# Spreading the HGRN level computation of heads 1 to 3 over the projection matmuls that follow, with the state mix started when the levels are done

A Trainium2 kernel in Tile, reviewed for correctness before it was run.

## The reference

~~~python
import math
import jax
import jax.numpy as jnp
from jax import lax
import numpy as np
D_MODEL = 2048
BATCH = 1
SEQ = 512
DEPTH = 2
GRID_W = 64
CTX_LEN = 256
D_MIX = D_MODEL
NORM_EPS = 1e-6
D_A = D_MIX // 4
A_HEADS = 4
A_HEAD_DIM = D_A // A_HEADS
A_CHUNK = 128
D_B = D_MIX // 4
B_HEADS = 4
B_KEY_DIM = D_B // B_HEADS
B_VAL_DIM = D_B // B_HEADS
B_CHUNK = 64
D_C = D_MIX // 2
C_HEADS = 4
C_HEAD_DIM = D_C // C_HEADS // 2
C_VAL_DIM = 2 * C_HEAD_DIM
Q_BLOCK = 128
ROPE_THETA = 10000.0
ROPE_AXIS_DIM = C_HEAD_DIM // 2
D_IN = 3 * D_A + 5 * D_B + 4 * D_C
kernel_name = 'hybrid_gmlp_hgrn2_diffattn_dit_trunk'
def rms_norm(x, w):
    xf = x.astype(jnp.float32)
    y = xf * lax.rsqrt(jnp.mean(xf * xf, axis=-1, keepdims=True) + NORM_EPS)
    return (y * w.astype(jnp.float32)).astype(x.dtype)
def layer_norm(x, w, b):
    xf = x.astype(jnp.float32)
    mu = jnp.mean(xf, axis=-1, keepdims=True)
    xc = xf - mu
    var = jnp.mean(xc * xc, axis=-1, keepdims=True)
    return (xc * lax.rsqrt(var + NORM_EPS) * w.astype(jnp.float32) + b.astype(jnp.float32)).astype(x.dtype)
def split_columns(p):
    sizes = (D_A, D_A, D_A, D_B, D_B, D_B, D_B, D_B, D_C, D_C, D_C, D_C)
    idx = np.cumsum(sizes)[:-1].tolist()
    return jnp.split(p, idx, axis=-1)
def axial_rope_tables(seq):
    rows = seq // GRID_W
    row_ids = jnp.repeat(jnp.arange(rows, dtype=jnp.float32), GRID_W)
    col_ids = jnp.tile(jnp.arange(GRID_W, dtype=jnp.float32), rows)
    inv = ROPE_THETA ** (-jnp.arange(0, ROPE_AXIS_DIM, 2, dtype=jnp.float32) / ROPE_AXIS_DIM)
    ang_r = row_ids[:, None] * inv[None, :]
    ang_c = col_ids[:, None] * inv[None, :]
    return (jnp.cos(ang_r), jnp.sin(ang_r), jnp.cos(ang_c), jnp.sin(ang_c))
def rope_rotate(x, cos, sin):
    x1, x2 = jnp.split(x.astype(jnp.float32), 2, axis=-1)
    cos = cos[:, None, None, :]
    sin = sin[:, None, None, :]
    return jnp.concatenate([x1 * cos - x2 * sin, x2 * cos + x1 * sin], axis=-1)
def rope_2d(x, tabs):
    cos_r, sin_r, cos_c, sin_c = tabs
    x_row, x_col = jnp.split(x, 2, axis=-1)
    y = jnp.concatenate([rope_rotate(x_row, cos_r, sin_r), rope_rotate(x_col, cos_c, sin_c)], axis=-1)
    return y.astype(x.dtype)
def gmlp_branch(u, v, z, ln_w, ln_b, ws, bs):
    bsz, t, _ = v.shape
    u = jax.nn.gelu(u, approximate=False)
    v = layer_norm(jax.nn.gelu(v, approximate=False), ln_w, ln_b)
    vr = v.reshape(bsz, t // A_CHUNK, A_CHUNK, A_HEADS, A_HEAD_DIM)
    s = jnp.einsum('hts,bnshd->bnthd', ws, vr) + bs.T[None, None, :, :, None]
    s = s.reshape(bsz, t, D_A)
    return u * s * jax.nn.silu(z)
def hgrn_heads(a):
    bsz, t, _ = a.shape
    return a.reshape(bsz, t, B_HEADS, a.shape[-1] // B_HEADS)
def hgrn_gates(a, lb):
    af = a.astype(jnp.float32)
    logf = jnp.logaddexp(jnp.log(lb), jnp.log1p(-lb) + jax.nn.log_sigmoid(af))
    k = (1.0 - lb) * jax.nn.sigmoid(-af)
    return hgrn_heads(k), hgrn_heads(logf)
def hgrn2_chunk_scan(q, k, v, logf, state0):
    bsz, t, h, _ = q.shape
    dv = v.shape[-1]
    n = t // B_CHUNK
    def to_chunks(a):
        return a.astype(jnp.float32).reshape(bsz, n, B_CHUNK, h, a.shape[-1]).transpose(1, 0, 2, 3, 4)
    lower = jnp.tril(jnp.ones((B_CHUNK, B_CHUNK), dtype=bool))[None, :, :, None, None]
    def step(state, inp):
        qc, kc, vc, gc = inp
        b = jnp.cumsum(gc, axis=1)
        o_inter = jnp.einsum('bthk,bhkv->bthv', qc * jnp.exp(b), state)
        decay = jnp.exp(jnp.where(lower, b[:, :, None] - b[:, None, :], -jnp.inf))
        scores = jnp.einsum('bthk,bshk,btshk->bths', qc, kc, decay)
        o_intra = jnp.einsum('bths,bshv->bthv', scores, vc)
        b_last = b[:, -1]
        k_dec = kc * jnp.exp(b_last[:, None] - b)
        new_state = jnp.exp(b_last)[..., None] * state + jnp.einsum('bshk,bshv->bhkv', k_dec, vc)
        return new_state, o_inter + o_intra
    final, out = lax.scan(step, state0, (to_chunks(q), to_chunks(k), to_chunks(v), to_chunks(logf)))
    out = out.transpose(1, 0, 2, 3, 4).reshape(bsz, t, h, dv)
    return final, out
def hgrn_output(o, z, norm_w):
    bsz, t = o.shape[0], o.shape[1]
    o = rms_norm(o.astype(z.dtype), norm_w).reshape(bsz, t, D_B)
    return o * jax.nn.silu(z)
def diff_attend(q, k, v, lam):
    s = jnp.einsum('bqhmd,bkhmd->bhmqk', q * (C_HEAD_DIM ** -0.5), k).astype(jnp.float32)
    p = jax.nn.softmax(s, axis=-1)
    w = p[:, :, 0] - lam * p[:, :, 1]
    return jnp.einsum('bhqk,bkhe->bqhe', w.astype(v.dtype), v)
def diff_output(o, z, subln_w, lam_init):
    bsz, t = o.shape[0], o.shape[1]
    o = (rms_norm(o, subln_w) * (1.0 - lam_init)).reshape(bsz, t, D_C)
    return o * jax.nn.silu(z)
def hybrid_layer(x, xc, c, c_ctx, ada_w, ada_b, norm_w, w_in, g_ln_w, g_ln_b, g_ws, g_bs,
                 lb_fwd, lb_bwd, h_norm_w, lam_params, lam_init, subln_w, w_out, rope, ctx_out):
    bsz, t, _ = x.shape
    shift, scale, gate = jnp.split(jax.nn.silu(c) @ ada_w + ada_b, 3, axis=-1)
    shift_c, scale_c, gate_c = jnp.split(jax.nn.silu(c_ctx) @ ada_w + ada_b, 3, axis=-1)
    h = rms_norm(x, norm_w) * (1.0 + scale[:, None]) + shift[:, None]
    hc = rms_norm(xc, norm_w) * (1.0 + scale_c) + shift_c
    (a_u, a_v, a_z, b_q, b_i, b_ff, b_fb, b_z, c_q, c_k, c_v, c_z) = split_columns(h @ w_in)
    (ac_u, ac_v, ac_z, bc_q, bc_i, bc_ff, bc_fb, bc_z, cc_q, cc_k, cc_v, cc_z) = split_columns(hc @ w_in)
    y_a = gmlp_branch(a_u, a_v, a_z, g_ln_w, g_ln_b, g_ws, g_bs)
    qx, vx = hgrn_heads(jax.nn.silu(b_q)), hgrn_heads(b_i)
    kfx, gfx = hgrn_gates(b_ff, lb_fwd)
    kbx, gbx = hgrn_gates(b_fb, lb_bwd)
    qcx, vcx = hgrn_heads(jax.nn.silu(bc_q)), hgrn_heads(bc_i)
    kfc, gfc = hgrn_gates(bc_ff, lb_fwd)
    kbc, gbc = hgrn_gates(bc_fb, lb_bwd)
    flip = lambda a: jnp.flip(a, axis=1)
    s0 = jnp.zeros((bsz, B_HEADS, B_KEY_DIM, B_VAL_DIM), jnp.float32)
    s_fwd, oc_f = hgrn2_chunk_scan(qcx, kfc, vcx, gfc, s0)
    _, ox_f = hgrn2_chunk_scan(qx, kfx, vx, gfx, s_fwd)
    s_bwd, oc_b = hgrn2_chunk_scan(flip(qcx), flip(kbc), flip(vcx), flip(gbc), s0)
    _, ox_b = hgrn2_chunk_scan(flip(qx), flip(kbx), flip(vx), flip(gbx), s_bwd)
    y_b = hgrn_output(ox_f + flip(ox_b), b_z, h_norm_w)
    lp = lam_params.astype(jnp.float32)
    lam = jnp.exp(jnp.sum(lp[0] * lp[1])) - jnp.exp(jnp.sum(lp[2] * lp[3])) + lam_init
    n_ctx = xc.shape[1]
    q_lat = rope_2d(c_q.reshape(bsz, t, C_HEADS, 2, C_HEAD_DIM), rope)
    k_lat = rope_2d(c_k.reshape(bsz, t, C_HEADS, 2, C_HEAD_DIM), rope)
    v_lat = c_v.reshape(bsz, t, C_HEADS, C_VAL_DIM)
    q_ctx = cc_q.reshape(bsz, n_ctx, C_HEADS, 2, C_HEAD_DIM)
    k_ctx = cc_k.reshape(bsz, n_ctx, C_HEADS, 2, C_HEAD_DIM)
    v_ctx = cc_v.reshape(bsz, n_ctx, C_HEADS, C_VAL_DIM)
    keys = jnp.concatenate([k_lat, k_ctx], axis=1)
    vals = jnp.concatenate([v_lat, v_ctx], axis=1)
    nb = t // Q_BLOCK
    q_blocks = q_lat.reshape(bsz, nb, Q_BLOCK, C_HEADS, 2, C_HEAD_DIM).transpose(1, 0, 2, 3, 4, 5)
    o_blocks = lax.map(lambda qb: diff_attend(qb, keys, vals, lam), q_blocks)
    o_lat = o_blocks.transpose(1, 0, 2, 3, 4).reshape(bsz, t, C_HEADS, C_VAL_DIM)
    y_c = diff_output(o_lat, c_z, subln_w, lam_init)
    y = jnp.concatenate([y_a, y_b, y_c], axis=-1) @ w_out
    x_new = x + gate[:, None] * y
    if ctx_out:
        yc_a = gmlp_branch(ac_u, ac_v, ac_z, g_ln_w, g_ln_b, g_ws, g_bs)
        yc_b = hgrn_output(oc_f + flip(oc_b), bc_z, h_norm_w)
        yc_c = diff_output(diff_attend(q_ctx, k_ctx, v_ctx, lam), cc_z, subln_w, lam_init)
        yc = jnp.concatenate([yc_a, yc_b, yc_c], axis=-1) @ w_out
        xc = xc + gate_c * yc
    return x_new, xc
def setup_inputs(seed: int = 0) -> dict:
    key = jax.random.key(seed)
    ks = jax.random.split(key, 20)
    f32 = jnp.float32
    def nrm(k, shape, s):
        return jax.random.normal(k, shape, f32) * s
    return {
        'x': nrm(ks[0], (BATCH, SEQ, D_MODEL), 1.0),
        'c': nrm(ks[1], (BATCH, D_MODEL), 1.0),
        'ctx': nrm(ks[2], (BATCH, CTX_LEN, D_MODEL), 1.0),
        'c_ctx': nrm(ks[3], (D_MODEL,), 1.0),
        'ada_w': nrm(ks[4], (DEPTH, D_MODEL, 3 * D_MODEL), 0.5 * D_MODEL ** -0.5),
        'ada_b': nrm(ks[5], (DEPTH, 3 * D_MODEL), 0.02),
        'norm_w': 1.0 + nrm(ks[6], (DEPTH, D_MODEL), 0.02),
        'w_in': nrm(ks[7], (DEPTH, D_MODEL, D_IN), D_MODEL ** -0.5),
        'gmlp_ln_w': 1.0 + nrm(ks[8], (DEPTH, D_A), 0.02),
        'gmlp_ln_b': nrm(ks[9], (DEPTH, D_A), 0.02),
        'gmlp_ws': nrm(ks[10], (DEPTH, A_HEADS, A_CHUNK, A_CHUNK), A_CHUNK ** -0.5),
        'gmlp_bs': 1.0 + nrm(ks[11], (DEPTH, A_HEADS, A_CHUNK), 0.02),
        'hgrn_lower_bounds': nrm(ks[12], (2, DEPTH, D_B), 0.1),
        'hgrn_norm_w': 1.0 + nrm(ks[13], (DEPTH, B_VAL_DIM), 0.02),
        'diff_lambda': nrm(ks[14], (DEPTH, 4, C_HEAD_DIM), 0.1),
        'diff_subln_w': 1.0 + nrm(ks[15], (DEPTH, C_VAL_DIM), 0.02),
        'w_out': nrm(ks[16], (DEPTH, D_MIX, D_MODEL), D_MIX ** -0.5),
        'final_norm_w': 1.0 + nrm(ks[17], (D_MODEL,), 0.02),
    }
def reference(x, c, ctx, c_ctx, ada_w, ada_b, norm_w, w_in, gmlp_ln_w, gmlp_ln_b, gmlp_ws, gmlp_bs,
              hgrn_lower_bounds, hgrn_norm_w, diff_lambda, diff_subln_w, w_out, final_norm_w):
    rope = axial_rope_tables(x.shape[1])
    lb_soft = jax.nn.softmax(hgrn_lower_bounds.astype(jnp.float32), axis=1)
    lb_cum = jnp.cumsum(lb_soft, axis=1)
    lb_all = lb_cum - lb_cum[:, :1]
    xc = ctx
    for layer in range(DEPTH):
        lam_init = 0.8 - 0.6 * math.exp(-0.3 * layer)
        x, xc = hybrid_layer(x, xc, c, c_ctx, ada_w[layer], ada_b[layer], norm_w[layer], w_in[layer],
                             gmlp_ln_w[layer], gmlp_ln_b[layer], gmlp_ws[layer], gmlp_bs[layer],
                             lb_all[0, layer], lb_all[1, layer], hgrn_norm_w[layer], diff_lambda[layer],
                             lam_init, diff_subln_w[layer], w_out[layer], rope, layer < DEPTH - 1)
    return rms_norm(x, final_norm_w)
_drawn_inputs = setup_inputs
def setup_inputs(seed=0):
    import zlib
    import numpy as np
    out = dict(_drawn_inputs(seed))
    spreads = {}
    factors = {'norm_w': 8.0,
     'gmlp_ln_w': 8.0,
     'gmlp_ln_b': 8.0,
     'gmlp_bs': 8.0,
     'hgrn_lower_bounds': 64.0,
     'hgrn_norm_w': 64.0,
     'diff_subln_w': 64.0,
     'final_norm_w': 8.27}
    for name, (base, spread) in spreads.items():
        noise = np.random.default_rng([zlib.crc32(name.encode()), seed]).standard_normal(out[name].shape)
        drawn = base * np.exp(spread * noise) if base else spread * noise
        out[name] = jnp.asarray(drawn.astype(out[name].dtype))
    for name, factor in factors.items():
        out[name] = (out[name] * factor).astype(out[name].dtype)
    return out
~~~

## The kernel before

This version passed the check below.

Parts that the change does not touch are left out, as marked.

~~~python
import math
from contextlib import ExitStack
import numpy as np
import concourse.bass as bass
import concourse.tile as tile
from concourse import mybir
from concourse.masks import make_identity
from concourse._compat import with_exitstack
F32 = mybir.dt.float32
F32R = mybir.dt.float32r
U8 = mybir.dt.uint8
BF16 = mybir.dt.bfloat16
AF = mybir.ActivationFunctionType
ALU = mybir.AluOpType
AX = mybir.AxisListType
PSUM = bass.MemoryType.PSUM
DRAM = bass.MemoryType.DRAM
P = 128
D = 2048
KT = D // P
LAT = 512
CTX = 256
T = LAT + CTX
NCH = T // P
NLAT = LAT // P
DEPTH = 2
EPS = 1e-6
SCALE = 128 ** -0.5
LEVELS = 7
MASKS = 5
FWD = (4, 5, 0, 1, 2, 3)
BWD = (5, 4, 3, 2, 1, 0)
COL = dict(au=0, av=4, az=8, bq=12, bi=16, bff=20, bfb=24, bz=28, cq=32, ck=40, cv=48, cz=56)
TOK = (16, 48, 52, 4)
PACK = dict(sel=2, ada_b=96, norm_w=32, hnorm=2, ln_w=8, ln_b=8, subln=4, dlam=8, lbs=16, fnorm=16, masks=MASKS * 32)
# ... lines 36 to 42 left out
):
    nc = tc.nc
    V, S, G = nc.vector, nc.scalar, nc.gpsimd
    cp = ctx.enter_context(tc.tile_pool(name="cp", bufs=1))
    ap = ctx.enter_context(tc.tile_pool(name="ap", bufs=1))
    wp = ctx.enter_context(tc.tile_pool(name="wp", bufs=1))
    gp = ctx.enter_context(tc.tile_pool(name="gp", bufs=1))
    sp = ctx.enter_context(tc.tile_pool(name="sp", bufs=3))
    ps = ctx.enter_context(tc.tile_pool(name="ps", bufs=1, space=PSUM))
    dp = ctx.enter_context(tc.tile_pool(name="dp", bufs=1, space=DRAM))
    uid = [0]
    pinned = [True]
    pinned_pe = [False]
    class PE:
        @staticmethod
        def kept(i):
            if pinned_pe[0]:
                tc.keep_in_program_order(i)
            return i
# ... lines 62 to 74 left out
    BUFS = dict(A6=2, B6=2, C6=2, K3=4, Q3=4, T3=4, WT=2)
    def g6(tag, dt=F32, shape=(P, 2, T)):
        return gp.tile(list(shape), dt, tag=tag, bufs=BUFS[tag], name=nm(tag))
    def g3(tag, dt=F32, shape=(P, T)):
        return gp.tile(list(shape), dt, tag=tag, bufs=BUFS[tag], name=nm(tag))
    def small(tag, shape, dt=F32, bufs=3):
        return sp.tile(list(shape), dt, tag=tag, bufs=bufs, name=nm(tag))
    def p_main(shape=(P, T)):
        return ps.tile(list(shape), F32, tag="pp", bufs=2, name=nm("pp"))
    def p_one(shape):
        return ps.tile(list(shape), F32, tag="a1", bufs=4, name=nm("a1"))
    def chunk_banks(n):
        return [(c, min(c + 4, n), p_one([P, 4, P])) for c in range(0, n, 4)]
    def const(name, shape, dt=F32):
        return cp.tile(list(shape), dt, tag=name, name=name)
# ... lines 90 to 105 left out
    sc = gp.tile([P, KT, 32], F32, tag="acc", bufs=1, name="sc")
# ... lines 107 to 113 left out
    def xslot(i):
        if 8 <= i < 12:
            return g3("Q3")
        if i % 2 == 0:
            xslots.append(g6("A6" if i < 4 else "B6" if i < 8 else "C6"))
        return xslots[-1][:, i % 2, :]
    def square_into(acc, src, a, b, first, eng):
# ... lines 121 to 126 left out
    def rstd_broadcast(acc, rb, lo, hi):
# ... lines 128 to 131 left out
        else:
            both = gp.tile([P, 4 * P], F32, tag="acc", bufs=1, name=nm("acc"))
# ... lines 134 to 196 left out
    def ada_slot(n0):
# ... lines 198 to 206 left out
        return ap.tile([P, 3, 256], F32, tag=tag, bufs=1, name=nm("adaw"))
# ... lines 208 to 231 left out
    def ada_dve(l, nb):
        acc = gp.tile([P, 2, 256], F32, tag="acc", bufs=1, name=nm("acc"))
        for kt in range(KT):
            if kt % 2 == 0:
                wt = wp.tile([P, 2, 256], F32, tag="adas", bufs=2, name=nm("adas"))
# ... lines 237 to 263 left out
    def act_tiles(i):
        hi = ap.tile([P, T], F32R, tag=f"hi{i}", bufs=1, name=nm(f"hi{i}"))
        lo = ap.tile([P, T], F32R, tag=f"lo{i}", bufs=1, name=nm(f"lo{i}"))
        return hi, lo
    def h_tile(l, kt, x, rb, tiles=None, parts=((0, 0, LAT), (1, LAT, T))):
        hi, lo = tiles or act_tiles(kt)
        t = g3("T3")
# ... lines 271 to 283 left out
    def w_split(raw, spare=None):
        if spare == "adas":
            wh, wl = (wp.tile([P, 4, P], F32R, tag="adas", bufs=2, name=nm("ws")) for _ in range(2))
        elif spare:
            wh, wl = (g3(t, F32R, (P, 4, P)) for t in spare)
        else:
            wh = wp.tile([P, 4, P], F32R, tag="wh", bufs=5, name=nm("wh"))
            wl = wp.tile([P, 4, P], F32R, tag="wl", bufs=5, name=nm("wl"))
# ... lines 292 to 295 left out
    def w_quarter(src, g, spare=None):
        raw = wp.tile([P, 4, P], F32, tag="raw", bufs=5, name=nm("raw"))
        load(raw, src[:, 4 * g : 4 * g + 4, :])
        return w_split(raw, spare)
    def tok_weights(src):
        out = []
        for kt in range(KT):
            raw = wp.tile([P, 4, P], F32, tag="raw", bufs=5, name=nm("raw"))
            load(raw.rearrange("p c n -> p (c n)"), src[kt])
            out.append(w_split(raw))
        return out
    class TokGroup:
        def __init__(self, nch):
            self.nch = nch
            self.banks = [p_one([P, 512]) for _ in range(nch - 4)]
            for _ in range(2):
                pair = ps.tile([P, 2, 512], F32, tag="pp", bufs=2, name=nm("pp"))
# ... lines 313 to 339 left out
    def mm_group(pt, wq, acts, g, ks=range(4), only=None):
        wh, wl = wq
        for dst, s in only or pt.ranges():
            shared = pt.host is not None and s.start == LAT
            for k in ks:
                kt = 4 * g + k
                hi, lo = acts[kt]
                for i, (w, a) in enumerate(((wh, hi), (wh, lo), (wl, hi))):
                    PE.matmul(
                        dst,
                        w[:, k, :],
                        a[:, s],
                        start=(kt == 0 and i == 0 and not shared),
                        stop=(kt == KT - 1 and i == 2),
                        skip_group_check=True,
                    )
    yscr = [[dp.tile([P, T], F32, tag=f"y{l}_{j}", name=f"y{l}_{j}") for j in range(12)] for l in range(DEPTH)]
    tscr = [[dp.tile([P, NCH, 512], F32, tag=f"t{l}_{g}", name=f"t{l}_{g}") for g in range(4)] for l in range(DEPTH)]
    xscr = [dp.tile([P, T], F32, tag=f"x1_{j}", name=f"x1_{j}") for j in range(KT)]
# ... lines 359 to 364 left out
    def prepare_rest():
        nonlocal rope_c, rope_s
        rope_c = load_const("rope_c", rope[0], [P, LAT])
        rope_s = load_const("rope_s", rope[1], [P, LAT])
        for l in range(DEPTH):
            lam_init = 0.8 - 0.6 * math.exp(-0.3 * l)
# ... lines 371 to 396 left out
        V.tensor_tensor(lb, e[:, :, 0, :], e[:, :, 1, :], op=ALU.add)
        V.tensor_tensor(lb, lb, e[:, :, 0, :], op=ALU.subtract)
        om = const("oml1", [P, 2, 4])
        V.tensor_scalar(om, lb, -1.0, 1.0, op0=ALU.mult, op1=ALU.add)
        lb_s[1], oml_s[1] = lb, om
    class Proj:
        def __init__(self, width, host=None):
            self.host = host
            if host is not None:
                self.parts = [(p_one([P, LAT]), 0, LAT)]
                if width > LAT:
                    self.parts.append((host.ap[:, T:], LAT, width))
            else:
                t = p_main((P, 2 * LAT))
                self.ap = t
                self.parts = [(t, 0, width)]
        def seg(self, n):
            for t, a, b in self.parts:
                if a < n:
                    e = min(b, n)
                    yield t[:, : e - a], slice(a, e)
        def ranges(self):
            for t, a, b in self.parts:
                for c in range(a, b, 512):
                    e = min(c + 512, b)
                    yield t[:, c - a : e - a], slice(c, e)
        def act(self, dst, func, n, scale=1.0):
            for src, s in self.seg(n):
                if func == AF.Copy:
                    S.copy(dst[:, s], src)
                else:
                    S.activation(dst[:, s], src, func, scale=scale)
        def mul(self, dst, other, n, w=None):
            for src, s in self.seg(n):
                if w is None:
                    V.tensor_tensor(dst[:, s], src, other[:, s], op=ALU.mult)
                else:
                    V.scalar_tensor_tensor(dst[:, s], src, w, other[:, s], op0=ALU.mult, op1=ALU.mult)
    class Layer:
        def __init__(self, l):
            self.l = l
            self.n = T if l < DEPTH - 1 else LAT
            self.nch = self.n // P
    def transpose_all(src, n):
        banks = chunk_banks(n)
        for a, b, pt in banks:
            for c in range(a, b):
                PE.transpose(pt[:, c - a, :], src[:, c * P : (c + 1) * P], ident)
        return banks
    class Hgrn:
        def __init__(self, L, hd):
            self.L, self.hd = L, hd
        def jobs(self):
            h = self.hd
            return [
                (COL["bff"] + h, True, lambda p: self.gate(p, 0)),
                (COL["bfb"] + h, True, lambda p: self.gate(p, 1)),
                (COL["bq"] + h, False, self.query),
                (COL["bz"] + h, False, self.last),
            ]
        def gate(self, p, d):
            l = self.L.l
            if d == 0:
                self.F2 = g6("B6")
                self.K2 = g6("A6")
            f = self.F2[:, 1 - d, :]
            k = self.K2[:, d, :]
            p.act(f, AF.Sigmoid, T)
            p.act(k, AF.Sigmoid, T, scale=-1.0)
            if l > 0:
                om = oml_s[l][:, d, self.hd : self.hd + 1]
                lb = lb_s[l][:, d, self.hd : self.hd + 1]
                V.tensor_scalar(f, f, om, lb, op0=ALU.mult, op1=ALU.add)
                G.tensor_scalar(k, k, om, None, op0=ALU.mult)
        def query(self, p):
            self.silu_query(p)
            for _ in self.levels():
                pass
        def silu_query(self, p):
            sg = g3("T3")
            p.act(sg, AF.Sigmoid, self.L.n)
            self.q = g3("T3")
            p.mul(self.q, sg, self.L.n)
        def levels(self):
            L, q = self.L, self.q
            n, nch = L.n, L.nch
            F2, K2 = self.F2, self.K2
            self.Q2 = Q2 = g6("C6")
            V.tensor_tensor(Q2[:, :, :n], F2[:, :, :n], view(q, 0, [[0, 2], [1, n]]), op=ALU.mult)
            ks = g3("T3")
            G.tensor_tensor(ks[:, :n], K2[:, 0, :n], K2[:, 1, :n], op=ALU.add)
            self.SC = SC = g3("K3", shape=(P, NCH, P))
            compact = SC[:, :nch, 0:32]
            yield
            pt = p_one([P, NCH, 32])
            for c in range(nch):
                for j in range(4):
                    cs = slice(c * P + 32 * j, c * P + 32 * j + 32)
                    PE.matmul(
                        pt[32 * j : 32 * j + 32, c, :],
                        ks[:, cs],
                        q[:, cs],
                        start=True,
                        stop=True,
                        tile_position=(0, 32 * j),
                    )
            V.tensor_tensor(compact, pt[:, :nch, :], view(fold, 0, [[0, nch], [1, 32]]), op=ALU.mult)
            Tb = g6("K3", shape=(P, 2, T // 2))
            tot, stride = F2, T
            other, ostride = Tb, T // 2
            for lv in range(LEVELS):
                m = 1 << lv
                km = g3("T3")
                S.copy(
                    km[:, :n].rearrange("p (j h i) -> p j h i", h=2, i=m),
                    view(K2, 0, [[2 * m, n // (2 * m)], [T + m, 2], [1, m]]),
                )
                yield
                w = max(m, 32)
                pt = p_one([P, NCH, w])
                for c in range(nch):
                    for j in range(P // w):
                        if m < 32:
                            rhs = view(Q2, c * P + 32 * j, [[2 * m, 16 // m], [T + m, 2], [1, m]])
                        else:
                            rhs = view(Q2, (1 - j % 2) * T + c * P + w * (j ^ 1), [[1, w]])
                        PE.matmul(
                            pt[w * j : w * j + w, c, :],
                            km[:, c * P + w * j : c * P + w * j + w],
                            rhs,
                            start=True,
                            stop=True,
                            tile_position=(0, w * j),
                        )
                if m < 32:
                    V.copy_predicated(compact, view(mask_s, lv * 32, [[0, nch], [1, 32]]), pt[:, :nch, :])
                else:
                    for j in range(P // w):
                        S.copy(SC[w * j : w * j + w, :nch, w * (j ^ 1) : w * (j ^ 1) + w], pt[w * j : w * j + w, :nch, :])
                if m == 16:
                    for j in range(1, 4):
                        S.copy(SC[32 * j : 32 * j + 32, :nch, 32 * j : 32 * j + 32], SC[32 * j : 32 * j + 32, :nch, 0:32])
                J, Jq = T // (2 * m), n // (2 * m)
                qv = view(Q2, 0, [[T + m, 2], [2 * m, Jq], [1, m]])
                V.tensor_tensor(qv, qv, view(tot, 1, [[stride - 1, 2], [2, Jq], [0, m]]), op=ALU.mult)
                kf = view(K2, 0, [[2 * m, J], [1, m]])
                G.tensor_tensor(kf, kf, view(tot, stride + 1, [[2, J], [0, m]]), op=ALU.mult)
                kb = view(K2, T + m, [[2 * m, J], [1, m]])
                G.tensor_tensor(kb, kb, view(tot, 0, [[2, J], [0, m]]), op=ALU.mult)
                G.tensor_tensor(
                    view(other, 0, [[ostride, 2], [1, J]]),
                    view(tot, 0, [[stride, 2], [2, J]]),
                    view(tot, 1, [[stride, 2], [2, J]]),
                    op=ALU.mult,
                )
                tot, other = other, tot
                stride, ostride = ostride, stride
            self.tot, self.tstride = tot, stride
            self.Kt = []
            for d in range(2):
                yield
                kt = g3("Q3", shape=(P, NCH, P))
                for a, b, pt in transpose_all(K2[:, d, :], NCH):
                    S.copy(kt[:, a:b, :], pt[:, : b - a, :])
                self.Kt.append(kt)
        def last(self, p):
            self.out_gate(p)
            return self.value
        def value(self):
            self.vt = g3("K3", shape=(P, NCH, P))
            load(self.vt, tscr[self.L.l][0][:, :, self.hd * P : (self.hd + 1) * P])
            self.mix()
            return self.finish
        def mix(self):
            L, vt = self.L, self.vt
            states = []
            for d, order in ((0, FWD), (1, BWD)):
                banks = chunk_banks(NCH)
                pk = lambda c: banks[c // 4][2][:, c % 4, :]
                for c in order[:-1]:
                    PE.matmul(pk(c), self.Kt[d][:, c, :], vt[:, c, :], start=True, stop=True)
                st = g3("Q3", shape=(P, NCH, P))
                for i in range(NCH - 1):
                    c, nx = order[i], order[i + 1]
                    if i == 0:
                        V.tensor_copy(st[:, nx, :], pk(c))
                    else:
                        tt = view(self.tot, (1 - d) * self.tstride + c, [[1, 1]])
                        V.scalar_tensor_tensor(
                            st[:, nx, :], st[:, c, :], tt, pk(c), op0=ALU.mult, op1=ALU.add
                        )
                states.append(st)
            self.o = o = g3("WT", shape=(P, NCH, P))
            ms = small("hms", [P, 8])
            for c in range(L.nch):
                po = p_one([P, P])
                cs = slice(c * P, (c + 1) * P)
                ops = [(self.SC[:, c, :], vt[:, c, :])]
                if c != FWD[0]:
                    ops.append((self.Q2[:, 1, cs], states[0][:, c, :]))
                if c != BWD[0]:
                    ops.append((self.Q2[:, 0, cs], states[1][:, c, :]))
                for i, (a, b) in enumerate(ops):
                    PE.matmul(po, a, b, start=(i == 0), stop=(i == len(ops) - 1))
                V.tensor_copy(o[:, c, :], po)
                junk = small("junk", [P, 256], BF16, bufs=1)
                S.activation(junk[:, :P], po, AF.Square, accum_out=ms[:, c : c + 1])
            nch = L.nch
            V.tensor_scalar(ms[:, :nch], ms[:, :nch], 1.0 / P, EPS, op0=ALU.mult, op1=ALU.add)
            rs = small("hrs", [P, 8])
            G.tensor_tensor(rs[:, :nch], ms[:, :nch], mhalf[:, :nch], op=ALU.pow)
            V.tensor_tensor(o[:, :nch, :], o[:, :nch, :], view(rs, 0, [[1, nch], [0, P]]), op=ALU.mult)
        def out_gate(self, p):
            L = self.L
            n, nch = L.n, L.nch
            sg = g3("T3")
            p.act(sg, AF.Sigmoid, n)
            self.y = g3("WT")
            p.mul(self.y, sg, n, hn_s[L.l][:, 0:1])
        def finish(self):
            L, y = self.L, self.y
            n, nch = L.n, L.nch
            y3 = y.rearrange("p (a b) -> p a b", b=P)
            for a, b, pt in transpose_all(self.o.rearrange("p a b -> p (a b)"), nch):
                V.tensor_tensor(y3[:, a:b, :], y3[:, a:b, :], pt[:, : b - a, :], op=ALU.mult)
            load(yscr[L.l][self.hd][:, :n], y[:, :n])
    class Attn:
        def __init__(self, L, hd):
            self.L, self.hd = L, hd
            self.k, self.q = [None, None], [None, None]
        def jobs(self):
            h = 2 * self.hd
            out = []
            for key, ctxn, fn in (("cz", False, self.out_gate), ("ck", True, self.key), ("cq", False, self.query)):
                for m in range(2):
                    out.append((COL[key] + h + m, ctxn, lambda p, m=m, fn=fn: fn(p, m)))
            return out
        def rotate(self, pt, n, tag):
            p = pt.ap
            sw = g3("T3")
            for a, b in ((0, 32), (32, 0), (64, 96), (96, 64)):
                S.copy(sw[a : a + 32, :LAT], p[b : b + 32, :LAT])
            r = g3("T3")
            V.tensor_tensor(r[:, :LAT], p[:, :LAT], rope_c, op=ALU.mult)
            if n > LAT:
                S.copy(r[:, LAT:n], p[:, LAT:n])
            V.tensor_tensor(sw[:, :LAT], sw[:, :LAT], rope_s, op=ALU.mult)
            V.tensor_tensor(r[:, :LAT], r[:, :LAT], sw[:, :LAT], op=ALU.add)
            hi, lo = g3(tag, F32R), g3(tag, F32R)
            split_into(hi[:, :n], lo[:, :n], r[:, :n])
            return hi, lo
        def key(self, p, m):
            self.k[m] = self.rotate(p, T, "K3")
        def value(self):
            self.vh = g6("A6", F32R, (P, NCH, 2 * P))
            self.vl = g6("A6", F32R, (P, NCH, 2 * P))
# ... lines 653 to 664 left out
        def query(self, p, m):
            self.q[m] = self.rotate(p, self.L.n, "Q3")
            if m == 0:
                self.value()
            if m == 1:
                nq = self.L.nch
                st = [self.scores(0)]
                for qt in range(nq):
                    if qt + 1 < nq:
                        st.append(self.scores(qt + 1))
                    self.mix(qt, *st[qt])
                for mm in range(2):
                    load(yscr[self.L.l][4 + 2 * self.hd + mm][:, : self.L.n], self.g[:, mm, : self.L.n])
        def scores(self, qt):
            l = self.L.l
            k0 = 0 if qt < NLAT else LAT
            nk = T - k0
            c0 = k0 // P
# ... lines 683 to 747 left out
    class Gmlp:
# ... lines 749 to 753 left out
        def jobs(self):
            u, z = (
                [(COL[key] + h, False, lambda p, h=h, fn=fn: fn(p, h)) for h in range(4)]
                for key, fn in (("au", self.up), ("az", self.out_gate))
            )
            return u + z
        def value(self):
            L = self.L
# ... lines 762 to 764 left out
            load(self.cst[:, 0, :], ws[L.l])
            load(self.cst[:, 1, :], bs[L.l].to_broadcast([P, 512]))
            for i, vt in enumerate(self.vt):
                e = min(3, nch - 3 * i)
                load(vt[:, :e, :], tscr[L.l][3][:, 3 * i : 3 * i + e, :])
        def mix(self):
            L = self.L
            l, n, nch = L.l, L.n, L.nch
            mv = small("mv", [P, NCH, 2], bufs=1)
            for c in range(nch):
                st = small("bst", [P, 6])
                V.bn_stats(st, self.vt[c // 3][:, c % 3, :])
                V.bn_aggr(mv[:, c, :], st)
            ve = small("ve", [P, 8], bufs=1)
            V.tensor_scalar(ve[:, :nch], mv[:, :nch, 1], EPS, None, op0=ALU.add)
            rs = small("lrs", [P, 8], bufs=1)
            G.tensor_tensor(rs[:, :nch], ve[:, :nch], mhalf[:, :nch], op=ALU.pow)
            for c in range(nch):
                v = self.vt[c // 3][:, c % 3, :]
                V.tensor_scalar(v, v, mv[:, c, 0:1], rs[:, c : c + 1], op0=ALU.subtract, op1=ALU.mult)
            prs = p_one([P, 512])
            PE.matmul(prs, ones, self.cst[:, 0, :], start=True, stop=True)
            for h in range(4):
                hs = slice(h * P, (h + 1) * P)
                b = self.cst[:, 1, hs]
                V.scalar_tensor_tensor(b, prs[:, hs], lnb_s[l][:, h : h + 1], b, op0=ALU.mult, op1=ALU.add)
            for h in range(4):
                hs = slice(h * P, (h + 1) * P)
                s = g3("Q3", shape=(P, NCH, P))
                for a, b, pt in chunk_banks(nch):
                    for c in range(a, b):
                        PE.matmul(
                            pt[:, c - a, :], self.vt[c // 3][:, c % 3, hs], self.cst[:, 0, hs], start=True, stop=True
                        )
                    V.scalar_tensor_tensor(
                        s[:, a:b, :],
                        pt[:, : b - a, :],
                        lnw_s[l][:, h : h + 1],
                        broadcast6(self.cst[:, 1, hs], b - a),
                        op0=ALU.mult,
                        op1=ALU.add,
                    )
                self.s[h] = s.rearrange("p a b -> p (a b)")
                G.tensor_tensor(self.s[h][:, :n], self.s[h][:, :n], self.u[h][:, :n], op=ALU.mult)
        def up(self, p, h):
            n = self.L.n
            if h == 0:
                pair = g6("B6")
                self.u[:2] = [pair[:, 0, :], pair[:, 1, :]]
            elif h > 1:
                self.u[h] = g3("K3")
            p.act(self.u[h], AF.Gelu, n)
            if h == 0:
                self.value()
            if h == 3:
                self.mix()
        def out_gate(self, p, h):
            n = self.L.n
            sg = g3("T3")
            p.act(sg, AF.Sigmoid, n)
            p.mul(sg, sg, n)
            y = self.s[h]
            V.tensor_tensor(y[:, :n], y[:, :n], sg[:, :n], op=ALU.mult)
            self.y[h] = y
    LEAD = 4
    AHEAD = 2
    AT = (4, 6)
    HEAD = 2
    CH = (1, 2)
    GM = (2, 3)
    TAILM = 2
    LASTW = (None, ("K3", "K3"), ("K3", "K3"), "adas")
    EARLY = 3
    TOKLAST = 4
    TOKFILL = (2, 2, 2, 3)
    LEVEL = 4
    LATE = 10
    TAILK = 2
    PREP = 16
    FILL = dict(Hgrn=8, Attn=7, Gmlp=4, Out=7)
    def advance(fill, n):
        for _ in range(n):
            if next(fill, 0) == 0:
                break
    def run_layer(l, xs, rb, pre, fillers, chain=None, ahead=()):
        L = Layer(l)
        units = [Hgrn(L, h) for h in range(4)] + [Attn(L, h) for h in range(4)]
        units[0].sibling, units[2].sibling = units[1], units[3]
        gm = Gmlp(L)
        units.append(gm)
        owner = [u for u in units for j in u.jobs()]
        jobs = [j for u in units for j in u.jobs()]
        width = lambda j: T if (j[1] or L.n == T) else LAT
        acts = []
        lead = jobs[:LEAD]
        fetch = lambda j: weights(w_in[l, j[0]])
        pts = []
        for i, j in enumerate(lead):
            pts.append(Proj(width(j), host=pts[i - 2] if i >= 2 else None))
        for g in range(4):
            qs = [w_quarter(w_in[l, j[0]], g) for j in lead]
            if chain is not None and g == 0:
                for part in ((0, 0, LAT), (1, LAT, T)):
                    for k in range(4):
                        if part[0] == 0:
                            acts.append(ahead[k] if k < len(ahead) else h_tile(l, k, xs[k], rb, parts=[part]))
                        else:
                            h_tile(l, k, xs[k], rb, acts[k], [part])
                        for i in (2, 3, 0, 1):
                            rng = [(d, c) for d, c in pts[i].ranges() if c.start == part[1]]
                            if rng:
                                mm_group(pts[i], qs[i], acts, g, [k], rng)
                        if part[0] == 0 and k in CH:
                            next(chain, None)
                continue
            for k in range(4):
                kt = 4 * g + k
                pre(kt + AHEAD)
                acts.append(h_tile(l, kt, xs[kt], rb))
                if kt < KT - TAILK:
                    for i in (0, 1, 2, 3) if l == 0 else (2, 3, 0, 1):
                        mm_group(pts[i], qs[i], acts, g, range(k, k + 1))
        for i in (0,2,1,3):
            mm_group(pts[i], qs[i], acts, 3, range(4 - TAILK, 4))
        n = L.n
        def out_act(pos):
            hi, lo = act_tiles(pos)
            if pos < 12:
                raw = g3("T3")
                load(raw[:, :n], yscr[l][pos][:, :n])
            else:
                raw = gm.y[pos - 12]
            split_into(hi[:, :n], lo[:, :n], raw[:, :n])
            return hi, lo
        rest = jobs[LEAD:]
        nxt = tok_weights(w_tok[l, 0])
        u0 = units[0]
        u0.gate(pts[0], 0)
        u0.silu_query(pts[2])
        u0.gate(pts[1], 1)
        u0.out_gate(pts[3])
        lv = u0.levels()
        next(lv)
        at = 0
        pinned[0] = False
        pinned_pe[0] = True
        for i in range(4):
            pt = TokGroup(NCH if i < 3 else L.nch)
            for _ in pt.mm(nxt, acts):
                at += 1
                if at % LEVEL == 0:
                    next(lv, None)
                advance(fillers, TOKFILL[at % 4])
            nxt = tok_weights(w_tok[l, i + 1]) if i < 3 else fetch(rest[0])
            pt.store(tscr[l][i], AF.Copy if i < 3 else AF.Gelu)
        pinned_pe[0] = False
        late = []
        for i, j in enumerate(rest):
            pt = Proj(width(j))
            for g in range(4):
                mm_group(pt, nxt[g], acts, g)
            nxt = fetch(rest[i + 1]) if i + 1 < len(rest) else weights(w_out[l, 0])
            if i == len(rest) - 1:
                outs = [out_act(pos) for pos in range(EARLY)]
            late = [fn() for fn in late if fn is not None]
            late.append(j[2](pt))
            if i == 0:
                if l == 0:
                    prepare_rest()
                late.append(u0.value())
            if i + 2 < len(rest):
                advance(fillers, FILL[type(owner[i + LEAD]).__name__])
        acts = outs + [out_act(pos) for pos in range(EARLY, KT)]
        xslot_reset()
        xs2 = []
        acc = g3("WT")
        def x_load(m):
            x = xslot(m)
            load(x[:, :n], (xT[m] if l == 0 else xscr[m])[:, :n])
            return x
        def x_update(m, x, src, a, b, eng):
            i = 1 if a >= LAT else 0
            V.scalar_tensor_tensor(
                x[:, a:b], src, adaT[l][:, 2 * KT + m, i : i + 1], x[:, a:b], op0=ALU.mult, op1=ALU.add
            )
            if eng is not None:
                square_into(acc, x, a, b, m == 0, eng)
        for m in range(KT - TAILM):
            pt = Proj(n)
            x = x_load(m)
            for g in range(4):
                mm_group(pt, nxt[g], acts, g)
            nxt = weights(w_out[l, m + 1])
            for a, b in ((0, LAT), (LAT, n)):
                if a < b:
                    x_update(m, x, pt.ap[:, a:b], a, b, None)
            square_into(acc, x, 0, n, m == 0, G)
            if l < DEPTH - 1:
                load(xscr[m], x)
            else:
                G.tensor_scalar(x[:, :n], x[:, :n], fn_s[:, m : m + 1], None, op0=ALU.mult)
            advance(fillers, FILL["Out"] if m < KT - 3 else 1000 if m == KT - 3 else 0)
            xs2.append(x)
        last = list(range(KT - TAILM, KT))
        ws_last = [nxt, [w_quarter(w_out[l, KT - 1], g, LASTW[g]) for g in range(4)]][2 - TAILM :]
        xs2 += [x_load(m) for m in last]
        pts = [Proj(n) for m in last]
        rb = g3("WT")
        half = LAT if n > LAT else LAT // 2
        for lo, hi in ((0, half), (half, n)):
            dst = slice(0, hi - lo) if lo == 0 else slice(LAT, LAT + hi - lo)
            steps = [(g, j) for j in range(TAILM) for g in range(4)]
            if lo > 0:
                if l < DEPTH - 1:
                    steps.sort()
                pinned_pe[0] = True
            for at, (g, j) in enumerate(steps):
                if lo > 0 and at in AT:
                    next(chain, None)
                if lo > 0 and at == AT[-1] and l < DEPTH - 1:
                    ahead = [h_tile(l + 1, k, xs2[k], rb, parts=[(0, 0, LAT)]) for k in range(HEAD)]
                mm_group(pts[j], ws_last[j][g], acts, g, only=[(pts[j].ap[:, dst], slice(lo, hi))])
                if g == 3:
                    x_update(last[j], xs2[last[j]], pts[j].ap[:, dst], lo, hi, V)
            pinned_pe[0] = False
            chain = rstd_broadcast(acc, rb, lo, hi)
            next(chain)
        if l == DEPTH - 1:
            for _ in chain:
                pass
            pairs = list(xslots)
            for h, (lo, hi) in enumerate(((0, half), (half, n))):
                for m in range(KT):
                    x = xs2[m]
                    if m in last:
                        V.scalar_tensor_tensor(
                            x[:, lo:hi], x[:, lo:hi], fn_s[:, m : m + 1], rb[:, lo:hi], op0=ALU.mult, op1=ALU.mult
                        )
                    else:
                        eng = G if m % GM[h] == GM[h] - 1 else V
                        eng.tensor_tensor(x[:, lo:hi], x[:, lo:hi], rb[:, lo:hi], op=ALU.mult)
                    if 8 <= m < 12:
# ... lines 1007 to 1016 left out
    for kt in range(KT):
        x = xslot(kt)
        load(x, xT[kt])
        square_into(acc, x, 0, T, kt == 0, V)
        xs.append(x)
    def pre0(i):
        if i < KT:
# ... lines 1024 to 1028 left out
    for _ in rstd_broadcast(acc, rb, 0, T):
        pass
    for i in range(1, AHEAD):
        pre0(i)
    def fill():
        late = None
        for l, b0 in ((0, 16), (1, 0)):
            for b in range(b0, 24):
                steps = ada_dve(l, b)
                for _ in range(LATE):
                    next(steps)
                    yield
                if late is not None:
                    ada_close(*late)
                late = (l, b, (yield from steps))
        ada_close(*late)
    xs, rb, chain, ahead = run_layer(0, xs, rb, pre0, fill())
    run_layer(1, xs, rb, lambda g: None, iter(()), chain, ahead)
def _rope_tables():
    f = np.float32
    rows = LAT // 64
    row_ids = np.repeat(np.arange(rows, dtype=f), 64)
    col_ids = np.tile(np.arange(64, dtype=f), rows)
    inv = (f(10000.0) ** (-np.arange(0, 64, 2, dtype=f) / f(64))).astype(f)
    cos, sin = np.zeros((P, LAT), f), np.zeros((P, LAT), f)
    for base, ids in ((0, row_ids), (64, col_ids)):
        ang = (inv[:, None] * ids[None, :]).astype(f)
# ... lines 1056 to 1104 left out
def kernel(**inputs):
    import concourse.bacc as _bacc
    from concourse.bass_utils import run_bass_kernel_spmd as _run
    nc = _bacc.Bacc("TRN2", target_bir_lowering=False, num_devices=1, dynamic_dma_scratch_size=1024)
    arrays, args = {}, []
    for name, a in _layouts(inputs).items():
        arrays[f"in_{name}_dram"] = a
        args.append(
            nc.dram_tensor(f"in_{name}_dram", a.shape, mybir.dt.from_np(a.dtype), kind="ExternalInput").ap()
        )
    args.append(nc.dram_tensor("out_0_dram", (KT, P, LAT), F32, kind="ExternalOutput").ap())
    with tile.TileContext(nc, schedule_with_timeline_sim=True) as tc:
        trunk(tc, *args)
    r = _run(nc, [arrays], core_ids=[0])
    got = r.results[0]["out_0_dram"]
    return np.ascontiguousarray(got.reshape(D, LAT).T).reshape(1, LAT, D)
~~~

## The change

In the old code, `query` ran all seven decay levels and both key transposes in one burst, so the tensor engine waited on a chain of Vector, GpSimd and Scalar work. The new code returns the `levels()` generator and advances it between weight quarters of the later projections, with tensor-engine work kept in program order. `QUARTER` estimates the time of one quarter and `PACE` the time of one level step, so the dependent chain hides behind dense matmuls. When a head's generator ends, its `value()` (load of v, state scan and output mix) is issued, and `finish` follows one job later.

~~~diff
--- before.py
+++ after.py
@@ -469,10 +469,9 @@
                 V.tensor_scalar(f, f, om, lb, op0=ALU.mult, op1=ALU.add)
                 G.tensor_scalar(k, k, om, None, op0=ALU.mult)
         def query(self, p):
             self.silu_query(p)
-            for _ in self.levels():
-                pass
+            return self, self.levels()
         def silu_query(self, p):
             sg = g3("T3")
             p.act(sg, AF.Sigmoid, self.L.n)
             self.q = g3("T3")
@@ -560,9 +559,8 @@
                     S.copy(kt[:, a:b, :], pt[:, : b - a, :])
                 self.Kt.append(kt)
         def last(self, p):
             self.out_gate(p)
-            return self.value
         def value(self):
             self.vt = g3("K3", shape=(P, NCH, P))
             load(self.vt, tscr[self.L.l][0][:, :, self.hd * P : (self.hd + 1) * P])
             self.mix()
@@ -837,8 +835,10 @@
     EARLY = 3
     TOKLAST = 4
     TOKFILL = (2, 2, 2, 3)
     LEVEL = 4
+    QUARTER = {T: 4.2, LAT: 2.7}
+    PACE = {T: 6.2, LAT: 5.2}
     LATE = 10
     TAILK = 2
     PREP = 16
     FILL = dict(Hgrn=8, Attn=7, Gmlp=4, Out=7)
@@ -917,18 +917,36 @@
                 advance(fillers, TOKFILL[at % 4])
             nxt = tok_weights(w_tok[l, i + 1]) if i < 3 else fetch(rest[0])
             pt.store(tscr[l][i], AF.Copy if i < 3 else AF.Gelu)
         pinned_pe[0] = False
-        late = []
+        late, ready, active, room = [], [], None, 0
         for i, j in enumerate(rest):
             pt = Proj(width(j))
             for g in range(4):
+                pinned_pe[0] = active is not None
                 mm_group(pt, nxt[g], acts, g)
+                if active is not None:
+                    room += QUARTER[width(j)]
+                    if room >= PACE[L.n]:
+                        room -= PACE[L.n]
+                        if next(active[1], 0) == 0:
+                            ready.append(active[0])
+                            active = None
+                pinned_pe[0] = False
             nxt = fetch(rest[i + 1]) if i + 1 < len(rest) else weights(w_out[l, 0])
             if i == len(rest) - 1:
                 outs = [out_act(pos) for pos in range(EARLY)]
             late = [fn() for fn in late if fn is not None]
-            late.append(j[2](pt))
+            got = j[2](pt)
+            if got is not None:
+                if active is not None:
+                    for _ in active[1]:
+                        pass
+                    ready.append(active[0])
+                active, room = got, 0
+                next(active[1])
+            late += [u.value() for u in ready]
+            ready.clear()
             if i == 0:
                 if l == 0:
                     prepare_rest()
                 late.append(u0.value())
~~~

## The check

The check is the build for the chip, then a run in the instruction-level simulator with its race detector on. The run must end, and the outputs must be finite and agree with the reference within bounds. The ways it can end:

A. it passes
B. a data race: two accesses to the same memory (SBUF, PSUM or DRAM) that nothing orders, a PSUM bank conflict among them
C. a semaphore race: a wait that different increments can meet, or an increment or clear that is not ordered with a wait and can change what the wait sees
D. deadlock or hang: instructions wait on each other for ever, whether the build finds the cycle, the simulator stops, or the run times out
E. NaN or inf turns up in an output or on the way
F. wrong values: finite, but they differ from the reference by more than the check allows
G. a read of memory that was never written or still holds another tile's data, or an access out of bounds
H. the build refuses the kernel: no space, an operand or instruction that the hardware rules do not allow, or a check of the builder such as low-precision accumulation
I. the chip stops the program with an error

## The review, before the run

**Generator protocol.** `levels()` yields 1 + 7 + 2 = 10 times. The `next(active[1])` after a query takes the first yield. The paced calls must then take nine more yields and the end, which is ten calls. A yield gives None and the end gives 0, so `next(active[1], 0) == 0` is sound. Since 4.2 < 6.2, no quarter owes two steps.

**When each head becomes ready, layer 0.** Every width is T, so k quarters give floor(4.2k/6.2) steps. k=14 gives 9 and k=15 gives 10. `rest` runs Hgrn1 at i=0..3, Hgrn2 at 4..7, Hgrn3 at 8..11 and Attn0 at 12..17 (cz, cz, ck, ck, cq, cq).
- Hgrn1 starts after i=2 and ends in the third quarter of i=6.
- Hgrn2 starts after i=6 and ends in i=10.
- Hgrn3 starts after i=10 and ends in the third quarter of i=14, which is Attn0's first `ck` job.

**Tag K3, four slots.** A Hgrn head needs three: `SC`, `Tb` and `vt`. `tot` starts as `F2` and swaps seven times, so it ends as `Tb`. `mix` reads it through `view(self.tot, ...)`, so both `SC` and `Tb` live until `mix`.
- Hgrn1 to Hgrn2: `vt` of Hgrn1 is written at the end of i=6, and Hgrn2's `SC` is first written in i=7. `mix` then frees three slots before Hgrn2's `Tb` is needed. Safe.
- Hgrn3 to Attn0: at the end of i=14, `got = j[2](pt)` runs first. That is `key(p, 0)`, whose `rotate(p, T, "K3")` makes `hi, lo = g3(tag, F32R), g3(tag, F32R)` and writes both. Only then does `late += [u.value() for u in ready]` make `self.vt = g3("K3", ...)`.

The four slots then hold `SC`, `Tb`, key hi and key lo, and `vt` is a fifth tile. `SC` and `Tb` are freed only by Hgrn3's `mix`, which multiplies by `vt`. The keys are freed only by Attn0's scores. Those also need `k[1]`, two more K3 tiles, which come after `vt` in the tag's order. First writes within a tag keep code order, so `vt` cannot overtake the keys. That closes a cycle.

The old code loaded `vt` at i=12, two jobs before the first key.

**Layer 1 has the same conflict.** i=11, 12 and 13 add 10.8 each, giving 32.4. i=14 brings it to 49.2, and the tenth step (52.0) comes in the first quarter of i=15. By then key 0 holds two slots and key 1 is issued before `vt`.

**Other slots.**
- A6 and B6 (two each): the next head's `gate` takes the second slot while the previous head is still in its levels. Safe.
- C6: each head's `Q2` overlaps only one neighbour's at a time. No Hgrn conflict found.
- Q3 (four): two `Kt` plus two `st` fill it, and Attn's queries come at i=16. Safe.
- WT (two): `y1` and `o1` are released by `finish` at i=7, which runs before Hgrn2's `out_gate`. Safe.
- T3 (four): across a yield, either `q` and `ks` or one `km` is held, which leaves room for `sg` or for `sw` and `r`. Safe.

**PSUM.** `pp` is 2 × 2 banks and `a1` is 4 banks, eight in all. Level matmuls use `a1` and the running projection uses `pp`, so no open accumulation group shares a bank with them.

**Races and numerics.** Semaphores are Tile's. Arithmetic and the order of `levels()`, `value()` and `finish` within a head are unchanged. `tscr` is stored before the loop, and `out_gate` has already set `y` when `finish` reads it.

**Least trusted place:** the hand-over from Hgrn3 to Attn0's keys, with `value()` issued after `j[2](pt)` under four K3 slots.

Chances: A 5%, B 1%, C 1%, D 88%, E 0.5%, F 1%, G 1%, H 2%, I 0.5%.

Forecast: D

## The result

The version deadlocked.

~~~text
DeadlockException: Deadlock detected!
Tile A6_1463_9171 (needed by I-9172, InstDMACopy from kernel.py::69) is waiting for a slot of tag 'A6' of pool 'gp' (bufs=2); all of that tag's slots are held by A6_1187_7759, A6_1188_7760.
Tile K3_1118_7350 (needed by I-7351, InstDMACopy from kernel.py::69) is waiting for a slot of tag 'K3' of pool 'gp' (bufs=4); all of that tag's slots are held by K3_1019_6554, K3_1116_7346, K3_1117_7347, K3_990_6380.
Tile red_1379_8554 (needed by I-8555, InstTensorReduce from kernel.py::250) is waiting for a slot of tag 'red' of pool 'sp' (bufs=2); all of that tag's slots are held by red_1141_7426, red_1191_7774.
Tile T3_1396_8688 (needed by I-8689, InstActivation from kernel.py::428) is waiting for a slot of tag 'T3' of pool 'gp' (bufs=4); all of that tag's slots are held by T3_1163_7588, T3_1184_7750, T3_1210_7919, T3_1378_8552.
Tile adas_1443_9023 (needed by I-9024, InstDMACopy from kernel.py::69) is waiting for a slot of tag 'adas' of pool 'wp' (bufs=2); all of that tag's slots are held by adas_1424_8876, adas_1442_9017.
Tile acc_1423_8875 (needed by I-8878, InstTensorScalarPtr from kernel.py::241) is waiting for a slot of tag 'acc' of pool 'gp' (bufs=1); all of that tag's slots are held by acc_1380_8556.
Tile pp_1425_8880 (needed by I-8881, InstMatmult from kernel.py::64) is waiting for a slot of tag 'pp' of pool 'ps' (bufs=2); all of that tag's slots are held by pp_1383_8567, pp_1400_8711.
Tile wh_1430_8985 (needed by I-8987, InstTensorCopy from kernel.py::282) is waiting for a slot of tag 'wh' of pool 'wp' (bufs=5); all of that tag's slots are held by wh_1402_8810, wh_1405_8816, wh_1408_8822, wh_1411_8828, wh_1427_8979.
Tile raw_1452_9144 (needed by I-9145, InstDMACopy from kernel.py::69) is waiting for a slot of tag 'raw' of pool 'wp' (bufs=5); all of that tag's slots are held by raw_1429_8983, raw_1432_8989, raw_1435_8995, raw_1446_9132, raw_1449_9138.
If the tiles on a line above must be live at the same time, raise bufs= for their tag or give some of them another tag.
  line 1134, in kernel: with tile.TileContext(nc, schedule_with_timeline_sim=True) as tc:
~~~

## Why

The fault is the new place of Hgrn's `value()`. The old `last` returned `self.value`, and the next job's `late = [fn() for fn in late if fn is not None]` ran it. Head 3's `bz` is trip i=11, so its `vt` was loaded at i=12, two trips before Attn0's first key at i=14. The change makes the load wait for the paced generator, and issues it only after the current job's own handler:

`got = j[2](pt)`
`late += [u.value() for u in ready]`

The message comes from layer 0. Later in code order than the stuck K3 tile there are waiting `acc` and `red` tiles whose first writers are at lines 241 and 250, inside `ada_dve`. Only `run_layer(0, ..., fill())` still drives that work.

In layer 0 head 3's generator starts at i=10. Each quarter adds 4.2 against a pace of 6.2. Ten calls need 62.0, and 15 quarters give 63.0. It therefore ends in the third quarter of i=14, the first `ck` job.

Code order on tag K3, `bufs=4`, is then:

1. `SC` of head 3, made before the generator's first yield.
2. `Tb`, made at the first paced step. After seven swaps `self.tot` is `Tb`, so `mix` still reads it.
3. Key hi and lo, from `rotate(p, T, "K3")` inside `j[2](pt)`.
4. `vt`, from `value()`.

The tool's names fit. The holders are K3_990, K3_1019, K3_1116 and K3_1117; the waiter is K3_1118, first written by an `InstDMACopy`. Among the loads whose tile's tag is printed, the only one into a K3 tile is Hgrn's `load(self.vt, ...)`. The second numbers run 7346, 7347, then 7350 with its load I-7351. That fits hi, lo, two split instructions, `vt` and its load.

The waiter stands last of the five. `vt` waits for any of the four slots. `SC` and `Tb` are released only after head 3's `mix`, which multiplies by `vt`. The key pair, earlier in code, is released only after Attn0's scores. Those are issued from `query` with m=1, after the second key, and that key's two K3 tiles come after `vt` in the tag. No slot can come free.

Every other waiter has a higher number than K3_1118, so it stands later in code. How each of those lines hangs on the K3 line was not traced.

No repair is shown. One that the evidence supports, not run: when j is Attn0's first key job and before `got = j[2](pt)`, run any generator that is still active to its end, append its unit to `ready` and set `active` to None, then issue `late += [u.value() for u in ready]` and clear the list. K3 then holds `SC`, `Tb` and `vt`. `mix` can run and free them, and the keys follow. This removes the cycle rather than hiding it.

Swapping the two lines without draining would mend layer 0 only. In layer 1 the pace is 5.2 and ten calls need 52.0. Trips 11 to 14 give 49.2, so the generator ends at i=15, with key 0 already in two slots and `SC` and `Tb` in the others. `bufs=5` would fail there too: key 1 stands before `vt`, so seven tiles precede or include it. Neither variant was run, and whether SBUF has room for seven slots is not shown.

Pinning the tensor engine's order is not needed to form the cycle. `QUARTER` and `PACE` matter only because they set the trip at which the generator ends. The evidence does not settle whether a further fault waits behind this one, and the body of `scores` is left out.

## On a chip

Nothing reaches a chip: the tool raises `DeadlockException` at `with tile.TileContext(nc, schedule_with_timeline_sim=True) as tc:`, while the program is still being built. The objection is not mere caution, since the four live tiles and `vt` truly cannot share four slots in this order. An unsatisfiable set of waits is what the Trainium skill's "Debugging Trainium Hangs" lists first among the causes of a kernel hang.

## The review in hindsight

The review named the cause and the right letter. What decided it was counting pace steps to find the trip at which each head ends, and then reading the order inside that trip: "Hgrn3 to Attn0: at the end of i=14, `got = j[2](pt)` runs first." Noticing that seven swaps leave `tot` in `Tb` made the fourth holder certain. Without that, K3 would have seemed to have a spare slot.

The tool's K3 line shows the predicted picture: two older holders, two adjacent key tiles, and a DMA load as the fifth. The review's layer 1 count is also sound by arithmetic, but no run reached it.

One step rests on code that is left out: that the first key's tiles stay live until scores that need `k[1]`. The printed `query` supports it, because it calls `scores` only when m is 1, and the four holders in the message agree.

## What to carry to other kernels

When work is deferred behind a pacing counter, compute the loop trip at which it finishes for every unit and every layer, and see which unit's tiles are created before it there. The last unit of one kind, handing over to the first of the next kind, is one place to count slots of a shared tag. If a late tile is the one whose use frees the earlier ones, check that it comes in code order before any further long-lived tiles that would take the slot it needs. Test a proposed reorder or a larger `bufs` against the other layer's widths as well, because the pace may end on a different trip there.
